# A change to a kernel

A Trainium2 kernel in raw Bass. Each change is traced through the code before it is run; then its result is given, and at the end why.

## The inputs

From the reference program:

~~~python
D_MODEL = 1024
BATCH = 1
SEQ = 512
DEPTH = 1
N_META = 16
ATT_HEADS = 4
ATT_HEAD_DIM = 64
ATT_V_DIM = 2 * ATT_HEAD_DIM
REC_HEADS = 4
REC_DK = 128
REC_DV = 128
ATT_WIDTH = ATT_HEADS * ATT_V_DIM
REC_WIDTH = REC_HEADS * REC_DV
MIX_WIDTH = ATT_WIDTH + REC_WIDTH
COL_SIZES = (
    ATT_HEADS * 2 * ATT_HEAD_DIM,
    ATT_HEADS * 2 * ATT_HEAD_DIM,
    ATT_WIDTH,
    REC_HEADS * REC_DK,
    REC_HEADS * REC_DK,
    REC_WIDTH,
    REC_WIDTH,
)
IN_COLS = sum(COL_SIZES)
SPLIT_POINTS = tuple(int(v) for v in np.cumsum(COL_SIZES)[:-1])
Q_BLOCK = 128
REC_CHUNK = 64
ROPE_THETA = 10000.0
PEER_HEADS = 8
PEER_QUERY_DIM = 256
N_KEYS = 128
N_EXPERTS = N_KEYS * N_KEYS
PEER_TOPK = 16
PEER_BLOCK = 128
EPS = 1e-6
EXPAND = 2
D_MIX = EXPAND * D_MODEL
D_SSD = D_MIX // 2
D_MLA = D_MIX - D_SSD
SSD_HEAD_DIM = 64
SSD_HEADS = D_SSD // SSD_HEAD_DIM
SSD_GROUPS = 2
SSD_HPG = SSD_HEADS // SSD_GROUPS
SSD_STATE = 128
CONV_WIDTH = 4
CHUNK = 128
MLA_HEADS = 8
D_FF = 2816
def setup_inputs(seed=0):
    out = dict(first_inputs(seed))
    for name, value in second_inputs(seed + 1).items():
        if name != "x":
            out[name + "_2"] = value
    return out
def setup_inputs(seed=0):
    import zlib
    import numpy as np
    out = dict(_drawn_inputs(seed))
    spreads = {}
    factors = {'rec_norm_w': 3.631,
     'diff_lambda_k2': 6.195,
     'diff_subln_w': 2.832,
     'final_norm_w': 2.75,
     'norm_ffn1_2': 2.745,
     'conv_b_2': 7.426,
     'd_skip_2': 28.158,
     'ssd_norm_w_2': 9.423,
     'q_norm_w_2': 8.0,
     'kv_norm_w_2': 3.312,
     'mla_norm_w_2': 9.015,
     'norm_ffn2_2': 3.38}
    for name, (base, spread) in spreads.items():
        noise = np.random.default_rng([zlib.crc32(name.encode()), seed]).standard_normal(out[name].shape)
        drawn = base * np.exp(spread * noise) if base else spread * noise
        out[name] = __import__('jax').numpy.asarray(drawn.astype(out[name].dtype))
    for name, factor in factors.items():
        out[name] = (out[name] * factor).astype(out[name].dtype)
    return out
~~~

## The kernel

This version passes the check below. Parts that the changes do not touch are left out, as marked.

~~~python
import math
from contextlib import ExitStack
import concourse.bass as bass
import numpy as np
from concourse import mybir
F32 = mybir.dt.float32
F32R = mybir.dt.float32r
U32 = mybir.dt.uint32
I32 = mybir.dt.int32
ALU = mybir.AluOpType
ACT = mybir.ActivationFunctionType
AX = mybir.AxisListType
P = 128
D = 1024
KC = D // P
T = 512
TT = T // P
# ... lines 18 to 20 left out
BANK = 512
EPS = 1e-6
NEG = -3.0e38
LOWEST = -3.4e38
AH, AHD, AV = 4, 64, 128
RH, RK = 4, 128
SUB = 16
LAM0 = 0.2
PH, TOPK, NK = 8, 16, 128
# ... lines 30 to 32 left out
SH, SHD, SG, SN = 16, 64, 2, 128
HPG = SH // SG
MH, NOPE, ROPE, MV = 8, 64, 32, 128
QKD = NOPE + ROPE
QL, KVL = 384, 256
class Chain:
    def __init__(self, engine, semaphore, start):
        self.engine, self.semaphore, self.count, self.base = engine, semaphore, start, 0
    def link(self, instruction):
        self.count += 1
        instruction.then_inc(self.semaphore, 1)
        self.engine.wait_ge(self.semaphore, self.base + self.count)
class Core:
    def __init__(self, nc, ctx):
        self.nc, self.ctx, self.steps, self.sems = nc, ctx, {}, {}
    def sem(self, name):
        if name not in self.sems:
            self.sems[name] = [self.nc.alloc_semaphore(name=numbered(name)), 0]
        return self.sems[name][0]
# ... lines 52 to 60 left out
class Signal:
    def __init__(self, core, name):
        self.core, self.name, self.handle = core, name, core.sem(name)
        self.base = core.sems[name][1]
    def at(self, n):
        return self.base + n
    def used(self, n):
        self.core.sems[self.name][1] = self.base + n
NAMES = {}
LIMIT = 229344
# ... lines 71 to 73 left out
def sbuf(nc, ctx, name, shape, dtype=F32):
    return ctx.enter_context(nc.sbuf_tensor(numbered(name), shape, dtype))
class Scratch:
    def __init__(self, nc, offset, end=None):
        self.nc, self.offset, self.end = nc, offset, end
    def sbuf(self, name, shape, dtype=F32):
        made = self.nc.alloc_sbuf_tensor_at(numbered(name), shape, dtype, offset=self.offset)
        self.offset += math.prod(shape[1:]) * 4 + 31 & ~31
        assert self.end is None or self.offset <= self.end, (name, self.offset, self.end)
        return made
def psum(nc, ctx, name, shape):
    return ctx.enter_context(nc.psum_tensor(numbered(name), shape, F32))
class Parts:
    def __init__(self, core, ctx, name, shape, scratch=None):
        def own(part):
            return sbuf(core.nc, ctx, part, shape, F32R) if scratch is None else scratch.sbuf(part, shape, F32R)
        self.high = own(f"{name}_high")
        self.low = own(f"{name}_low")
# ... lines 92 to 95 left out
def norm_to_features(core, x, ident, feat, scale, bias=None, meta=None, rstd_out=None, scratch=None, ahead=None):
    nc = core.nc
    first = NM if meta is not None else 0
# ... lines 99 to 102 left out
        sq = own("norm_sq", [P, 2, D])
        ss = own("norm_ss", [P, TT + 1])
        rstd = own("norm_rstd", [P, TT + 1])
        diag = own("norm_diag", [P, TT + 1, P])
        full = own("norm_full", [P, 4, T])
        banks = [psum(nc, ctx, f"norm_bank{i}", [P, BANK]) for i in range(7)]
        mbank = psum(nc, ctx, "norm_meta", [P, KC * NM])
        ss_clear, sq_done, sq_dve, ms_ready, rstd_ready, diag_ready, turned, whole, high, low = [
            Signal(core, f"norm_{n}") for n in ("ss_clear", "sq_done", "sq_dve", "ms_ready", "rstd_ready", "diag_ready",
                                                "turned", "whole", "high", "low")]
# ... lines 113 to 269 left out
    def __init__(self, source, wide, ranges, outs, k0=0, width=P):
        self.source, self.wide, self.ranges, self.outs = source, wide, ranges, outs
        self.k0, self.width = k0, width
def feature_slab(source, b, ranges, first):
    return Slab(source[b], False, ranges, list(range(first, first + len(ranges))))
def token_slabs(source, ranges, first, width=BANK):
    return [Slab(source[:, k:k + 2, :], True, ranges, list(range(first, first + len(ranges))), k, width)
            for k in range(0, KC, 2)]
class Weights:
    RAW = 3
    def __init__(self, core, ctx, name, slabs, rooms=None, ring=2):
        self.slabs, self.n, self.RING = slabs, len(slabs), ring
        if rooms is None:
            self.raw = sbuf(core.nc, ctx, f"{name}_raw", [P, self.RAW, D])
            self.w = Parts(core, ctx, f"{name}_w", [P, self.RING, D])
        else:
            self.raw = rooms[0].sbuf(f"{name}_raw", [P, self.RAW, D])
            self.w = Parts(core, ctx, f"{name}_w", [P, self.RING, D], rooms[1])
        self.arrived = [Signal(core, f"{name}_in{i}") for i in range(self.RAW)]
        self.high, self.low, self.used = [Signal(core, f"{name}_{n}") for n in ("high", "low", "used")]
        self.loaded = self.split = 0
# ... lines 291 to 295 left out
    def load(self, sp, n):
        slab, slot = self.slabs[n], n % self.RAW
        if n >= self.RAW:
            sp.wait_ge(self.low.handle, self.low.at(n - self.RAW + 1))
        dst = self.view(self.raw, slot, slab) if slab.wide else self.raw[:, slot, :]
        sp.dma_start(dst, slab.source).then_inc(self.arrived[slot].handle, 16)
    def split_high(self, act, n):
        ring, size = self.arrived[n % self.RAW], self.taken(self.slabs[n])
# ... lines 304 to 309 left out
        size = self.taken(self.slabs[n])
# ... lines 311 to 313 left out
    def load_first(self, sp):
        for n in range(self.RAW):
            self.load(sp, n)
        self.loaded = self.RAW
    def high_first(self, act):
        for n in range(self.RING):
            self.split_high(act, n)
    def low_first(self, dve):
        for n in range(self.RING):
            self.split_low(dve, n)
        self.split = self.RING
# ... lines 325 to 334 left out
def project(core, feat, weights, moves, beside=None, beside_dve=None, before_moves=None, beside_act=None, beside_pe=None,
            banks_used=8):
    nc = core.nc
    BANKS = banks_used
    slabs = weights.slabs
# ... lines 340 to 342 left out
        out_done, moved = [Signal(core, f"proj_{n}") for n in ("out_done", "moved")]
        low, used, taken = weights.low, weights.used, weights.taken
# ... lines 345 to 411 left out
    slabs, moves = [], []
# ... lines 413 to 427 left out
def projection_and_attention(core, t, dram, feat, weights, moves, gate_at, late_at):
    nc = core.nc
    ACH = 768
    PARTS = 9 * D // ACH
    N_ADA = PARTS * KC
    scale = AHD ** -0.5
# ... lines 434 to 436 left out
    slabs = weights.slabs
# ... lines 438 to 445 left out
    with ExitStack() as ctx:
# ... lines 447 to 462 left out
        turn_bank = psum(nc, ctx, "rot_bank", [P, 2, BANK])
# ... lines 464 to 472 left out
        out_done, moved = [core.sem(f"proj_{n}") for n in ("out_done", "moved")]
        mask_in = core.sem("mask_in")
        scored, max_ready, exp_done, weighed, turned, turned_moved, summed, out_moved = [
            core.sem(f"att_{n}") for n in ("scored", "max", "exp", "weighed", "turned", "turned_moved", "summed", "out_moved")]
        low, used = weights.low, weights.used
# ... lines 478 to 578 left out
            def sums(u):
                h, i = units[u]
                pe.wait_ge(turned_moved, 2 * u + 2)
                v = slice(h * AV, (h + 1) * AV)
                pe.matmul(out_bank, w_meta[:, u % 2, :], t.tm_meta[:, 0, v], start=True, stop=False)
                for j in range(i + 1):
                    last = pe.matmul(out_bank, w_turned[:, u % 2, j, :], t.tm[:, 0, j, v], start=False, stop=(j == i))
                last.then_inc(summed, 1)
# ... lines 587 to 607 left out
            def move(e):
                for dst, rows, cols in moves[e]:
                    last = act.activation(dst, bank_of(e)[rows, cols], ACT.Copy)
                last.then_inc(moved, 1)
# ... lines 612 to 660 left out
        def _(dve):
# ... lines 662 to 683 left out
            def maxima(u):
                for half in range(2):
# ... lines 686 to 688 left out
                    diag = parts[-1][0][:, parts[-1][2] - P:parts[-1][2]]
# ... lines 690 to 718 left out
            for u in range(N):
# ... lines 720 to 724 left out
                modulation(ADA_PLAIN + (N_ADA - ADA_PLAIN) * (u + 1) // N)
# ... lines 726 to 733 stand in the diff
    BR = 4
# ... lines 735 to 741 stand in the diff
        row_i = room.sbuf("row_i", [P, P], I32)
        col_i = room.sbuf("col_i", [P, P], I32)
# ... lines 744 to 761 stand in the diff
        l_done, l_moved, l_copied = [core.sem(f"gla_{n}") for n in ("l_done", "l_moved", "l_copied")]
        k_turned, k_moved, s_summed, s_ready, o_summed = [
            core.sem(f"scan_{n}") for n in ("k_turned", "k_moved", "s_summed", "s_ready", "o_summed")]
# ... lines 765 to 770 stand in the diff
            return slice(0, NM) if m == 0 else slice(NM + (m - 1) * P, NM + m * P)
        def size(m):
            return NM if m == 0 else P
        def values(m):
            return t.tm_meta[:, 1, :] if m == 0 else t.tm[:, 1, m - 1, :]
# ... lines 776 to 785 left out
        @block.sync
# ... lines 787 to 792 stand in the diff
            pool.iota(col_i[:, :], pattern=[[1, P]], base=0, channel_multiplier=0).then_inc(counted, 1)
# ... lines 794 to 797 left out
        def _(act):
            act.activation(k, k, ACT.Sigmoid).then_inc(sigmoids, 1)
            act.activation(q, q, ACT.Silu).then_inc(sigmoids, 1)
            act.activation(t.rg[:, 0:2, :], t.rg[:, 0:2, :], ACT.Silu).then_inc(gates, 1)
            for i in range(2):
                act.activation(sq[:, i * BANK:(i + 1) * BANK], t.mixed[:, i, :], ACT.Square).then_inc(squared, 1)
            def move_gate(u):
                act.wait_ge(gates_done, u + 1)
                act.activation(t.gate[:, u // 2, (u % 2) * BANK:(u % 2 + 1) * BANK], side[1 + u % 2][:, :], ACT.Copy,
                               scale=GATES[u // 2][1]).then_inc(gates_moved, 1)
            def kept(lv, n):
# ... lines 809 to 812 left out
                for at in range(0, P, 2 * b):
                    last = act.activation(pairs[at:at + b, n, :, at + b:at + 2 * b],
                                          l_bank[n % BR][at:at + b, :, at + b:at + 2 * b], ACT.Copy)
                last.then_inc(l_copied, 1)
            def move_keys(m):
# ... lines 818 to 824 stand in the diff
                act.wait_ge(folded, 2 * (LV - 2) + c + 1)
                act.activation(halves(kd[:, :, lo - NM:hi - NM], P // 2, True), halves(k[:, :, lo:hi], P // 2, True), ACT.Copy)\
# ... lines 827 to 830 left out
            act.activation(ss[:, :, 0:4], ss[:, :, 0:4], ACT.Sqrt).then_inc(rstd_ready, 1)
# ... lines 832 to 847 left out
            for n in range(2):
                act.wait_ge(o_summed, n + 1)
                act.activation(t.rec[:, n, :], o_bank[n], ACT.Copy)
                act.activation(sq[:, n * BANK:(n + 1) * BANK], o_bank[n], ACT.Square).then_inc(squared, 1)
# ... lines 852 to 854 left out
            act.activation(ss[:, :, 4:8], ss[:, :, 4:8], ACT.Sqrt).then_inc(rstd_ready, 1)
            act.wait_ge(o_summed, 4)
            act.activation(t.rec[:, 3, :], o_bank[3], ACT.Copy)
            for g in range(4):
                act.wait_ge(turned, g + 1)
# ... lines 860 to 865 stand in the diff
            dve.memset(ones[:, :], 1.0).then_inc(ones_ready, 1)
            dve.wait_ge(counted, 2)
            dve.tensor_tensor(apart_i[:, :], row_i[:, :], col_i[:, :], ALU.bitwise_xor).then_inc(told_apart, 1)
            def mean_squares(part):
# ... lines 870 to 873 left out
                dve.reciprocal(own, own).then_inc(ms_ready, 1)
# ... lines 875 to 910 left out
            def next_gain(j):
                own = gain[j][:, :, 1:] if j == 4 else gain[j]
                two = own.rearrange("p h (m w) -> p h m w", w=2)
# ... lines 914 to 966 left out
            dve.wait_ge(gates, 1)
# ... lines 968 to 970 left out
            for u in range(4):
# ... lines 972 to 978 stand in the diff
                if u >= 2:
                    pe.wait_ge(gates_moved, u - 1)
                col = GATES[u // 2][0] * D + (u % 2) * BANK
                pe.matmul(side[1 + u % 2][:, :], ones[:, :], t.ada_acc[:, col:col + BANK], start=True, stop=True)\
                    .then_inc(gates_done, 1)
            def turn_keys(m):
# ... lines 985 to 989 left out
                if m in (1, 3):
                    pe.wait_ge(k_moved, 1 if m == 1 else 2)
                src = k if m == 0 else kd
                at = span(0) if m == 0 else slice((m - 1) * P, m * P)
                for h in range(RH):
                    last = pe.transpose(side[int(m == 2)][0:size(m), h * RK:(h + 1) * RK], src[:, h, at], t.ident[:, :])
                last.then_inc(k_turned, 1)
            def state_sums(m):
                pe.wait_ge(k_moved, m + 1)
                if m in (1, 3):
# ... lines 1000 to 1006 stand in the diff
                g = lv * TT + n
# ... lines 1008 to 1067 left out
            for u in range(4):
                i, c = u // 2, u % 2
                for f in range(KC):
# ... lines 1071 to 1079 stand in the diff
    END = 54
    with ExitStack() as ctx:
        feat = room.sbuf("mixed_t", [P, KC, W])
        ss = room.sbuf("head_ss", [P, 2, KC])
        banks = [psum(nc, ctx, f"merge_bank{i}", [P, BANK]) for i in range(4)]
        squared, sums, ms_ready, rstd_ready, gates, scaled, turned, moved, out_done = [
# ... lines 1086 to 1094 left out
        def _(act):
# ... lines 1096 to 1108 left out
            for g in range(4):
                act.wait_ge(turned.handle, turned.at(g + 1))
                for f in (2 * g, 2 * g + 1):
                    act.activation(feat[:, f, :], banks[g][:, (f % 2) * W:(f % 2 + 1) * W], ACT.Copy,
                                   scale=t.mixed_scale[:, f:f + 1]).then_inc(moved.handle, 1)
# ... lines 1114 to 1149 left out
        def _(pe):
# ... lines 1151 to 1162 left out
            for u in range(4):
                i, c = u // 2, u % 2
                for k in range(KC):
                    last = pe.matmul(banks[u][:, :], feat[:, k, i * P:(i + 1) * P], w_out[:, c, k, :],
                                     start=(k == 0), stop=(k == KC - 1))
                    if k == KC - 1:
                        last.then_inc(out_done.handle, 1)
                    beside.sums(pe, 18 + 8 * u + k + 1)
            beside.sums(pe, END)
        for s, n in ((squared, 4), (sums, 2), (ms_ready, 1), (rstd_ready, 1), (gates, 1),
# ... lines 1173 to 1207 stand in the diff
    first = 2 * half
    with ExitStack() as ctx:
        sq = room.sbuf("peer_sq", [P, 2, D])
        ss = room.sbuf("peer_ss", [P, 2])
        diag = room.sbuf("peer_diag", [P, 2, P])
        full = room.sbuf("peer_full", [P, 2, 2, W])
        banks = [psum(nc, ctx, f"peer_bank{i}", [P, 2, W]) for i in range(4)]
        row_in, sq_act, sq_dve, ms_ready, rstd_ready, diag_ready, turned, whole, high, low = [
            Signal(core, f"peer_{n}") for n in ("row_in", "sq_act", "sq_dve", "ms_ready", "rstd_ready", "diag_ready2", "turned",
                                                "whole", "high", "low")]
        block = ctx.enter_context(nc.Block(no_gpsimd_drain=True))
        @block.sync
        def _(sp):
# ... lines 1221 to 1228 stand in the diff
        @block.scalar
        def _(act):
            act.activation(sq[:, 0, :], t.x[:, first, :], ACT.Square, accum_out=ss[:, 0:1]).then_inc(sq_act.handle, 1)
            beside.weights(act, 3)
            act.wait_ge(ms_ready.handle, ms_ready.at(1))
            act.activation(ss[:, :], ss[:, :], ACT.Sqrt).then_inc(rstd_ready.handle, 1)
            beside.weights(act, 8)
            for g in range(4):
                act.wait_ge(whole.handle, whole.at(g + 1))
                act.activation(feat.high[:, 2 * g:2 * g + 2, :], full[:, g % 2, :, :], ACT.Copy).then_inc(high.handle, 1)
                beside.weights(act, 9 + 2 * g)
            beside.weights(act, END)
# ... lines 1241 to 1248 stand in the diff
            dve.wait_ge(sq_act.handle, sq_act.at(1))
            dve.wait_ge(sq_dve.handle, sq_dve.at(1))
            chain.link(dve.tensor_scalar(ss[:, :], ss[:, :], 1.0 / D, EPS, ALU.mult, ALU.add))
            dve.reciprocal(ss[:, :], ss[:, :]).then_inc(ms_ready.handle, 1)
# ... lines 1253 to 1256 left out
            last.then_inc(diag_ready.handle, 1)
# ... lines 1258 to 1262 left out
            for g in range(5):
                if g < 4:
# ... lines 1265 to 1270 left out
                    last.then_inc(whole.handle, 1)
                if g >= 1:
                    two = slice(2 * g - 2, 2 * g)
                    dve.wait_ge(high.handle, high.at(g))
                    dve.tensor_tensor(feat.low[:, two, :], full[:, (g - 1) % 2, :, :], feat.high[:, two, :].bitcast(F32),
# ... lines 1276 to 1283 stand in the diff
            pe.wait_ge(diag_ready.handle, diag_ready.at(1))
            for g in range(4):
                for f in (2 * g, 2 * g + 1):
                    for i in range(2):
                        last = pe.matmul(banks[g][:, f % 2, i * P:(i + 1) * P], t.x[:, first + i, f * P:(f + 1) * P],
# ... lines 1289 to 1296 stand in the diff
            s.used(n)
        beside.advance(END)
def peer_scores(core, t, dram, half, feat, weights, keys, keys_in, query, scores, beside, experts):
    nc = core.nc
    W = 2 * P
    QB, RING, PACE = 2 * PH, weights.RING, 7
    END = PACE * QB + 8
    with ExitStack() as ctx:
# ... lines 1305 to 1307 left out
        low, q_done = weights.low, weights.used
        block = ctx.enter_context(nc.Block(no_gpsimd_drain=True))
        @block.sync
        def _(sp):
            if half == 0:
                experts.load(sp, dram)
            for b in range(weights.loaded, QB):
                weights.load(sp, b)
        @block.gpsimd
        def _(pool):
# ... lines 1318 to 1324 stand in the diff
                if b >= 3:
                    act.wait_ge(s_done.handle, s_done.at(b - 2))
                act.activation(query[:, b % 3, :], q_bank[b % 2][:, 0:W], ACT.Copy).then_inc(q_moved.handle, 1)
                if b + RING < QB:
                    weights.split_high(act, b + RING)
                if half == 0 and b == 9:
                    experts.exponentials(act, 0)
# ... lines 1332 to 1338 stand in the diff
                    weights.split_low(dve, b + RING)
                if half == 0 and b >= 5:
# ... lines 1341 to 1344 left out
                dve.tensor_copy(scores[:, at:at + 2 * PH + 1:2 * PH, :], s_bank[b % 2][:, 0:2, :]).then_inc(s_moved.handle, 1)
# ... lines 1346 to 1378 left out
class Alone:
    def gathers(self, pool, k):
        pass
    def dots(self, dve, k):
        pass
    def weights(self, act, k):
        pass
    def sums(self, pe, k):
        pass
    def advance(self, k):
        pass
class Experts:
    RING, UNITS, AHEAD = 6, TT * PH, 2
    SETS = AHEAD + 1
# ... lines 1393 to 1399 stand in the diff
        self.rows = room.sbuf("rows", [P, self.RING, 2 * D])
        self.rows_end = room.offset
        self.hid = room.sbuf("hid", [P, 3, self.RING])
        self.diag = room.sbuf("diag", [P, self.RING, P])
        self.step16 = room.sbuf("step16", [P, TOPK])
        self.s_rest = room.sbuf("s_rest", [P, 2, NK])
        self.top = room.sbuf("top", [P, 2, TOPK])
# ... lines 1407 to 1415 left out
        self.key = room.sbuf("key", [P, 2, TOPK])
# ... lines 1417 to 1423 stand in the diff
            core.sem(f"route_{n}") for n in ("routed", "logits", "exped", "gated")]
        self.dotted, self.diag_ready, self.slot_free, self.added = [
            core.sem(f"slot_{n}") for n in ("dotted", "diag_ready", "free", "added")]
# ... lines 1427 to 1429 left out
    def bank(self, tile):
# ... lines 1431 to 1433 left out
    def load(self, sp, dram):
        sp.dma_start(self.step16[:, :], dram["step16"]).then_inc(self.step_in, 16)
# ... lines 1436 to 1447 left out
    def dots(self, dve, k):
        while self.n_dve < self.upto(k, self.LEAD_DVE):
# ... lines 1450 to 1454 left out
            dve.tensor_tensor_reduce(out=self.rows[:, b, 0:D], in0=self.rows[:, b, 0:D], in1=self.hidden[:, tile, :],
                                     scale=1.0, scalar=0.0, op0=ALU.mult, op1=ALU.add,
                                     accum_out=self.hid[:, 0, b:b + 1]).then_inc(self.dotted, 1)
# ... lines 1458 to 1466 left out
        chain = self.core.chain(act, "act_step")
# ... lines 1468 to 1488 left out
    def sums(self, pe, k):
        while self.n_pe < self.upto(k, 0):
            n = self.n_pe
            b, tile = n % self.RING, n // SLOTS
            pe.wait_ge(self.diag_ready, n + 1)
            if n % SLOTS == 0 and tile >= 2:
                pe.wait_ge(self.added, 1 if tile == 2 else 3)
            for c in range(2):
                last = pe.matmul(self.y[self.bank(tile)][:, c * BANK:(c + 1) * BANK], self.diag[:, b, :],
                                 self.rows[:, b, D + c * BANK:D + (c + 1) * BANK],
                                 start=(n % SLOTS == 0), stop=(n % SLOTS == SLOTS - 1))
            last.then_inc(self.slot_free, 1)
            self.n_pe += 1
# ... lines 1502 to 1504 left out
        self.chain = self.core.chain(dve, "dve_step")
# ... lines 1506 to 1511 left out
    def route_unit(self, unit):
        top, top_i, top_f, best, best_i, soft = self.top, self.top_i, self.top_f, self.best, self.best_i, self.soft
        part_i, part_f, hit, key, cand = self.part_i, self.part_f, self.hit, self.key, self.cand
        SETS, AHEAD = self.SETS, self.AHEAD
# ... lines 1516 to 1541 left out
        flat = cand[:, :, :].rearrange("p a b -> p (a b)")
# ... lines 1543 to 1585 left out
def experts_and_feed_forward(core, t, dram, e, feat, rooms, scale_gate, w_gate, w_up, w_down, next_pieces):
    nc = core.nc
    W = 2 * P
# ... lines 1589 to 1593 left out
    RAW, RING = 3, 2
# ... lines 1595 to 1602 left out
    squares = rooms[0].sbuf("tile_sq", [P, D])
    ss = rooms[0].sbuf("tile_ss", [P, 2])
    turn = rooms[0].sbuf("tile_diag", [P, P])
    full = rooms[0].sbuf("tile_full", [P, 2, 4, P])
# ... lines 1607 to 1615 left out
        last_in, sums, means, roots, normed, turn_ready, turned, whole, high, featured = [
            core.sem(f"tile_{n}") for n in ("last_in", "sums", "means", "roots", "normed", "turn_ready", "turned", "whole",
                                            "high", "featured")]
        w_in = [core.sem(f"early_in{i}") for i in range(RAW)]
        w_high, w_low, used, silu_done, act_full, act_high, act_done, summed, scaled, added = [
            core.sem(f"early_{n}") for n in ("high", "low", "used", "silu", "full", "act_high", "act_done", "summed", "scaled",
                                             "added")]
# ... lines 1623 to 1822 left out
    def __init__(self, block, banks, feat, pieces, ready, turn):
        self.block, self.banks, self.feat, self.pieces, self.ready, self.turn = block, banks, feat, pieces, ready, turn
def mixer_out(core, t, ctx, dram, m, a, act_t, weights, gate, scale, shift, feat, pieces, gap, room, head_room):
    nc = core.nc
    n_blocks, low, used = weights.n, weights.low, weights.used
# ... lines 1828 to 1830 left out
    sq = room.sbuf("out_sq", [P, 2, BANK])
    ss = gap.sbuf("out_ss", [P, 2, TT])
    rstd = gap.sbuf("out_rstd", [P, TT])
    diag = gap.sbuf("out_diag", [P, TT, P])
    full = room.sbuf("out_full", [P, 4, T])
    banks = [psum(nc, ctx, f"out_bank{u}", [P, BANK]) for u in range(2 * TT)]
    summed, scaled, added, squared, means, roots, diags, turned, whole, high, low_done = [
        Signal(core, f"out_{n}") for n in ("summed", "scaled", "added", "squared", "means", "roots", "diags", "turned",
                                           "whole", "high", "low")]
# ... lines 1840 to 1935 left out
        for n, (first, end) in enumerate(groups):
# ... lines 1937 to 1949 left out
        chain = core.chain(dve, "dve_step")
# ... lines 1951 to 1971 left out
        for n, (first, end) in enumerate(groups):
# ... lines 1973 to 2006 left out
    def __init__(self, core, ctx, sources, raw=None):
        self.sources, self.n = sources, len(sources)
        if raw is None:
            self.raw = sbuf(core.nc, ctx, "piece_raw", [P, self.RING, D])
            self.place(core, ctx)
        else:
            self.raw = raw
        self.arrived = [Signal(core, f"piece_in{i}") for i in range(self.RING)]
        self.high_done, self.low_done, self.used = [Signal(core, f"piece_{n}") for n in ("high", "low", "used")]
    def place(self, core, ctx, scratch=None):
        self.w = Parts(core, ctx, "piece_w", [P, self.RING, D], scratch)
    def load(self, sp, p):
        if p >= self.RING:
            sp.wait_ge(self.low_done.handle, self.low_done.at(p - self.RING + 1))
        sp.dma_start(self.raw[:, p % self.RING, :], self.sources[p]).then_inc(self.arrived[p % self.RING].handle, 16)
# ... lines 2022 to 2032 left out
    def load_first(self, sp):
        for p in range(self.RING):
            self.load(sp, p)
    def high_first(self, act):
        for p in range(self.RING):
            self.high(act, p)
    def low_first(self, dve):
        for p in range(self.RING):
            self.low(dve, p)
# ... lines 2042 to 2052 left out
    def __init__(self, core, t, room, w_dram, out):
        self.t, self.w_dram = t, w_dram
        self.w = room.sbuf("rows_w", [P, D])
        self.sq = room.sbuf("rows_sq", [P, 2, BANK])
        self.ss = room.sbuf("rows_ss", [P, 2, TT])
        self.rstd = room.sbuf("rows_rstd", [P, TT])
        self.w_in, self.squared, self.means, self.roots, self.done, self.stored = [
            core.sem(f"rows_{n}") for n in ("w_in", "squared", "means", "roots", "done", "stored")]
        self.chain = lambda dve: core.chain(dve, "dve_step")
        self.rows = out.rearrange("o (t p) d -> p (o t) d", p=P)
    def load(self, sp):
        sp.dma_start(self.w[:, :], self.w_dram.broadcast_to([P, D])).then_inc(self.w_in, 16)
# ... lines 2065 to 2094 left out
def swiglu(core, t, gate, feat=None, first=0, pieces=None, joined=None, room=None, rows=None):
    nc = core.nc
    tiles = range(first, TT)
    W, UNITS = len(tiles) * P, 2 * len(tiles)
# ... lines 2099 to 2439 left out
        def move(act, b):
            act.wait_ge(turned, b + 1)
            src = bank[b % 2][:, :].rearrange("p (c s) -> p c s", c=TT)
            dst = m.x_tok[:, :, b * P:(b + 1) * P] if b < XB else m.b_tok[:, :, b - XB, :]
            act.activation(dst, src, ACT.Copy).then_inc(moved_act, 1)
# ... lines 2445 to 2670 left out
def mla_attention(core, t, dram, m, a, ahead):
# ... lines 2672 to 2675 left out
    SR = 3
    with ExitStack() as ctx:
# ... lines 2678 to 2680 left out
        H = D // SG
# ... lines 2682 to 2712 left out
            def values(u):
                h, i = units[u]
                pe.wait_ge(turned_moved, u + 1)
                if u >= 2:
                    pe.wait_ge(out_moved, u - 1)
                for j in range(i + 1):
                    last = pe.matmul(out_bank[u % 2][:, :], p_turned[:, u % 2, j, :], a.v[:, j, h * MV:(h + 1) * MV],
                                     start=(j == 0), stop=(j == i))
                last.then_inc(summed, 1)
# ... lines 2722 to 2868 left out
def build(nc, dram, out):
    NAMES.clear()
    with ExitStack() as ctx:
# ... lines 2872 to 2881 left out
        with ExitStack() as first:
# ... lines 2883 to 2898 left out
            mixed_at = nc.sbuf_base
            t.mixed = sbuf(nc, first, "mixed", [P, TT, BANK])
            with ExitStack() as proj:
                token_feat = Parts(core, proj, "feat", [P, KC, NT])
                slabs, moves = first_slabs(t, dram)
# ... lines 2904 to 2909 left out
            behind = nc.sbuf_base
# ... lines 2911 to 2949 stand in the diff
            pieces = Pieces(core, ctx, feed_forward_pieces(*ffn1),
                            Scratch(nc, hidden_at - 16 * D, hidden_at).sbuf("piece_raw", [P, Pieces.RING, D]))
# ... lines 2952 to 3046 left out
~~~

## The check

Each version is built for the chip and then run in the instruction-level simulator with its race detector on. The run must end, and the outputs must be finite and agree with the reference within bounds. A version can fail by a data race, a semaphore race, a deadlock, NaN or inf, wrong values, a read of memory that it has not written, or a refusal by the build. The simulator fills memory that was never written with NaN and refuses most reads of bytes that still belong to an earlier tile. The race detector takes semaphore waits and drains, with what follows from them, as order. Queue order serves between TensorE's matmuls and transposes, except in the row-tile case below; on another engine it does not order a compute instruction's write after an earlier compute instruction's read, whatever the distance. It also counts as data races, when nothing orders them, two engines on one PSUM bank and 32-partition quadrant, reads included; two matmuls from different row tiles of one tiling mode into one bank and quadrant; and two Pool instructions in which different Q7 cores both read or both write the same 16 partitions, the cores being counted from each operand's start partition. A wait on an engine's compute instruction covers its earlier compute instructions. Most reads of SBUF or PSUM bytes last written under another tensor's name are refused, padding included.

## Change 1, to the kernel above

~~~diff
--- before.py
+++ after.py
@@ -726,8 +726,9 @@
                 maxima(u)
             weigh(N - 1)
         weights.close()
-def scan_and_merge(core, t, dram, w_out, room, sq):
+def scan_merge_features(core, t, dram, w_out, y, room, tall, flat, spare, sq, feat_parts, hidden, row_w, weights, keys, keys_in):
     nc = core.nc
+    PARTS = ((0, 1), (3, 4), (6, 7))
     GATES = ((2, 0.5), (5, 1.0), (8, 0.5))
     Q, K = 2 * AH, 2 * AH + RH
     LV, OPEN = 7, 5
@@ -735,7 +736,7 @@
     W, W2 = RH * RK, 2 * P
     CHUNK = T // 2
     with ExitStack() as ctx:
-        qe = room.sbuf("qe", [P, RH, T])
+        qe = tall.sbuf("qe", [P, RH, T])
         gain = [t.fm[:, AH:2 * AH, :]]
         for j in range(1, LV + 1):
             gain.append(room.sbuf(f"gain{2 ** j}", [P, RH, (NT if j <= 4 else T) // 2 ** j])[:, :, :])
@@ -744,18 +745,27 @@
         apart_i = room.sbuf("apart_i", [P, P], I32)
         apart = room.sbuf("apart", [P, P])
         beyond = room.sbuf("beyond", [P, OPEN, P])
-        keys = room.sbuf("keys_t", [P, 2, W])
-        ones = room.sbuf("ones", [P, P])
-        ss = room.sbuf("head_ss", [P, 2, KC])
+        keys_t = flat.sbuf("keys_t", [P, 2, W])
+        ones = spare.sbuf("ones", [P, P])
+        norm_w = spare.sbuf("norm_w", [P, 3, KC])
+        ss = spare.sbuf("head_ss", [P, 2, KC])
+        behind = Scratch(nc, t.meta_at + 4 * D, None)
+        tile_sq = behind.sbuf("peer_sq", [P, 2, D])
+        tile_ss = spare.sbuf("peer_ss", [P, 2])
+        diag = behind.sbuf("peer_diag", [P, 2, P])
+        full = behind.sbuf("peer_full", [P, 2, 2, W2])
         kd = t.tm[:, 0, :, :]
         pairs = t.fm[:, 0:TT, 0:W].rearrange("p n (h s) -> p n h s", s=P)
         state = t.fm[:, TT:2 * TT, 0:W].rearrange("p m (h v) -> p m h v", v=RK)
         feat = qe[:, :, :].rearrange("p h (u n) -> p (h u) n", n=W2)
-        side = [psum(nc, ctx, f"side_bank{i}", [P, W]) for i in range(3)]
+        side = [y[0][:, 0:W], y[0][:, W:2 * W], y[1][:, 0:W]]
+        cols = y[1][:, W:W + 6 * KC].rearrange("p (m a f) -> p m a f", a=2, f=KC)
         l_bank = [psum(nc, ctx, f"l_bank{i}", [P, RH, P]) for i in range(BR)]
         o_bank = [bank[:, :, :].rearrange("p h s -> p (h s)") for bank in l_bank]
-        turn_bank = [side[0][:, :], side[1][:, :], side[2][:, :], o_bank[0]]
-        ones_ready, gates_done, gates_moved = [core.sem(f"mod_{n}") for n in ("ones", "gates", "gates_moved")]
+        turn_bank = [side[0], side[1], side[2], o_bank[0]]
+        peer_bank = [l_bank[(g + 1) % BR][:, :, :].rearrange("p (u c) s -> p u (c s)", u=2) for g in range(4)]
+        ones_ready, gates_done, gates_moved, norms_in, cols_done = [
+            core.sem(f"mod_{n}") for n in ("ones", "gates", "gates_moved", "norms_in", "cols")]
         counted, apart_ready, told_apart, sigmoids, keys_ready, queries_ready, folded, last_keys, last_copied, last_queries = [
             core.sem(f"gla_{n}") for n in ("counted", "apart_ready", "told_apart", "sigmoids", "keys_ready", "queries_ready",
                                            "folded", "last_keys", "last_copied", "last_queries")]
@@ -765,6 +775,10 @@
         w_loaded, squared, ms_ready, rstd_ready, gates, scaled, turned, moved, out_done = [
             core.sem(f"merge_{n}") for n in ("w_in", "squared", "ms", "rstd", "gates", "scaled", "turned", "moved",
                                              "out_done")]
+        x_added = core.sem("merge_x_added")
+        row_in, sq_act, sq_dve, tile_ms, tile_rstd, diag_ready, bank_turned, whole, high, low = [
+            core.sem(f"peer_{n}") for n in ("row_in", "sq_act", "sq_dve", "ms", "rstd", "diag_ready2", "turned", "whole",
+                                            "high", "low")]
         block = ctx.enter_context(nc.Block(no_gpsimd_drain=True))
         q, k = t.fm[:, Q:Q + RH, :], t.fm[:, K:K + RH, :]
         def span(m):
@@ -787,6 +801,13 @@
         def _(sp):
             for c in range(2):
                 sp.dma_start(w_out[:, c, :, :], dram["w_out_t"][c]).then_inc(w_loaded, 16)
+            sp.dma_start(norm_w[:, :, :], dram["norms_2"]).then_inc(norms_in, 16)
+            sp.wait_ge(gates_done, 2)
+            sp.dma_start(row_w[:, :], dram["ffn_norm_w"].broadcast_to([P, D])).then_inc(row_in, 16)
+            sp.wait_ge(s_ready, TT)
+            weights.load_first(sp)
+            sp.wait_ge(out_done, 4)
+            sp.dma_start(keys[:, :, :], dram["peer_subkeys"]).then_inc(keys_in.handle, 16)
         @block.gpsimd
         def _(pool):
             pool.iota(row_i[:, :], pattern=[[0, P]], base=0, channel_multiplier=1).then_inc(counted, 1)
@@ -818,7 +839,7 @@
                 act.wait_ge(k_turned, m + 1)
                 if m >= 2:
                     act.wait_ge(s_summed, m - 1)
-                act.activation(keys[0:size(m), m % 2, :], side[int(m == 2)][0:size(m), :], ACT.Copy).then_inc(k_moved, 1)
+                act.activation(keys_t[0:size(m), m % 2, :], side[int(m == 2)][0:size(m), :], ACT.Copy).then_inc(k_moved, 1)
             def last_halves(c):
                 tiles = slice(2 * c, min(2 * c + 2, TT - 1))
                 lo, hi = NM + tiles.start * P, NM + tiles.stop * P
@@ -860,6 +881,14 @@
                 for f in (2 * g, 2 * g + 1):
                     act.activation(feat[:, f, :], turn_bank[g][:, (f % 2) * W2:(f % 2 + 1) * W2], ACT.Copy,
                                    scale=t.mixed_scale[:, f:f + 1]).then_inc(moved, 1)
+            act.wait_ge(x_added, 2)
+            act.activation(tile_sq[:, 0, :], t.x[:, 0, :], ACT.Square, accum_out=tile_ss[:, 0:1]).then_inc(sq_act, 1)
+            act.wait_ge(tile_ms, 1)
+            act.activation(tile_ss[:, :], tile_ss[:, :], ACT.Sqrt).then_inc(tile_rstd, 1)
+            weights.high_first(act)
+            for g in range(4):
+                act.wait_ge(whole, g + 1)
+                act.activation(feat_parts.high[:, 2 * g:2 * g + 2, :], full[:, g % 2, :, :], ACT.Copy).then_inc(high, 1)
         @block.vector
         def _(dve):
             chain = core.chain(dve, "dve_step")
@@ -972,7 +1001,41 @@
                 tile, c = u // 2, u % 2
                 dve.wait_ge(out_done, u + 1)
                 x = t.x[:, tile, c * BANK:(c + 1) * BANK]
-                dve.tensor_tensor(x, x, turn_bank[u], ALU.add)
+                dve.tensor_tensor(x, x, turn_bank[u], ALU.add).then_inc(x_added, 1)
+            dve.wait_ge(x_added, 4)
+            dve.tensor_tensor_reduce(out=tile_sq[:, 1, :], in0=t.x[:, 1, :], in1=t.x[:, 1, :], scale=1.0,
+                                     scalar=0.0, op0=ALU.mult, op1=ALU.add, accum_out=tile_ss[:, 1:2]).then_inc(sq_dve, 1)
+            dve.wait_ge(sq_act, 1)
+            dve.wait_ge(sq_dve, 1)
+            chain.link(dve.tensor_scalar(tile_ss[:, :], tile_ss[:, :], 1.0 / D, EPS, ALU.mult, ALU.add))
+            dve.reciprocal(tile_ss[:, :], tile_ss[:, :]).then_inc(tile_ms, 1)
+            dve.wait_ge(tile_rstd, 1)
+            for i in range(2):
+                last = dve.tensor_scalar(diag[:, i, :], t.ident[:, :], tile_ss[:, i:i + 1], None, ALU.mult)
+            last.then_inc(diag_ready, 1)
+            dve.wait_ge(row_in, 16)
+            for i in range(2):
+                dve.scalar_tensor_tensor(hidden[:, i, :], t.x[:, i, :], tile_ss[:, i:i + 1], row_w[:, :], ALU.mult, ALU.mult)
+            weights.low_first(dve)
+            for g in range(5):
+                if g < 4:
+                    dve.wait_ge(bank_turned, g + 1)
+                    if g >= 2:
+                        dve.wait_ge(low, g - 1)
+                    for f in (2 * g, 2 * g + 1):
+                        last = dve.tensor_scalar(full[:, g % 2, f % 2, :], peer_bank[g][:, f % 2, :], t.ffn_norm[:, f:f + 1],
+                                                 None, ALU.mult)
+                    last.then_inc(whole, 1)
+                if g >= 1:
+                    two = slice(2 * g - 2, 2 * g)
+                    dve.wait_ge(high, g)
+                    dve.tensor_tensor(feat_parts.low[:, two, :], full[:, (g - 1) % 2, :, :],
+                                      feat_parts.high[:, two, :].bitcast(F32), ALU.subtract).then_inc(low, 1)
+            dve.wait_ge(norms_in, 16)
+            dve.wait_ge(cols_done, 1)
+            chain.link(dve.tensor_copy(t.shift[:, :, :], cols[:, :, 0, :]))
+            chain.link(dve.tensor_scalar(t.scale[:, :, :], cols[:, :, 1, :], 1.0, None, ALU.add))
+            chain.link(dve.tensor_tensor(t.scale[:, :, :], t.scale[:, :, :], norm_w[:, :, :], ALU.mult))
         @block.tensor
         def _(pe):
             def gate_row(u):
@@ -1000,7 +1063,7 @@
                     pe.wait_ge(s_ready, 1 if m == 1 else 2)
                 for h in range(RH):
                     w = slice(h * RK, (h + 1) * RK)
-                    last = pe.matmul(side[1 if m == 2 else 2][:, w], keys[0:size(m), m % 2, w], values(m)[:, w],
+                    last = pe.matmul(side[1 if m == 2 else 2][:, w], keys_t[0:size(m), m % 2, w], values(m)[:, w],
                                      start=True, stop=True)
                 last.then_inc(s_summed, 1)
             def level(lv, n):
@@ -1071,9 +1134,26 @@
                     last = pe.matmul(turn_bank[u], feat[:, f, i * P:(i + 1) * P], w_out[:, c, f, :],
                                      start=(f == 0), stop=(f == KC - 1))
                 last.then_inc(out_done, 1)
+            for part, pair_of in enumerate(PARTS):
+                for a, m in enumerate(pair_of):
+                    for f in range(KC):
+                        col = m * D + f * P
+                        last = pe.matmul(cols[:, part, a, f:f + 1], t.ada_acc[:, col:col + P], ones[:, 0:1],
+                                         start=True, stop=True)
+            last.then_inc(cols_done, 1)
+            pe.wait_ge(diag_ready, 1)
+            for g in range(4):
+                for f in (2 * g, 2 * g + 1):
+                    for i in range(2):
+                        last = pe.matmul(peer_bank[g][:, f % 2, i * P:(i + 1) * P], t.x[:, i, f * P:(f + 1) * P], diag[:, i, :],
+                                         start=True, stop=True)
+                last.then_inc(bank_turned, 1)
         for name, n in (("squared", 4), ("ms", 2), ("rstd", 2), ("gates", 1), ("scaled", 3), ("turned", 4), ("moved", KC),
                         ("out_done", 4)):
             Signal(core, f"merge_{name}").used(n)
+        for name, n in (("row_in", 16), ("sq_act", 1), ("sq_dve", 1), ("ms", 1), ("rstd", 1), ("diag_ready2", 1), ("turned", 4),
+                        ("whole", 4), ("high", 4), ("low", 4)):
+            Signal(core, f"peer_{name}").used(n)
 def first_merge(core, t, dram, w_out, half, room, sq, beside):
     nc = core.nc
     W = 2 * P
@@ -1173,35 +1253,7 @@
                      (scaled, 4), (turned, 4), (moved, KC), (out_done, 4)):
             s.used(n)
         beside.advance(END)
-class Modulation:
-    PARTS = ((0, 1), (3, 4), (6, 7))
-    def __init__(self, core, t, dram, room, bank):
-        self.t, self.norms = t, dram["norms_2"]
-        self.cols = bank[:, 0:6 * KC].rearrange("p (m a f) -> p m a f", a=2, f=KC)
-        self.ones = room.sbuf("mod_ones", [P, P])
-        self.norm_w = room.sbuf("norm_w", [P, 3, KC])
-        self.norms_in, self.ones_ready, self.done = [core.sem(f"mod_{n}") for n in ("norms_in", "ones", "cols")]
-    def load(self, sp):
-        sp.dma_start(self.norm_w[:, :, :], self.norms).then_inc(self.norms_in, 16)
-    def ones_set(self, dve):
-        dve.memset(self.ones[:, :], 1.0).then_inc(self.ones_ready, 1)
-    def sums(self, pe):
-        pe.wait_ge(self.ones_ready, 2)
-        for part, pair_of in enumerate(self.PARTS):
-            for a, m in enumerate(pair_of):
-                for f in range(KC):
-                    col = m * D + f * P
-                    last = pe.matmul(self.cols[:, part, a, f:f + 1], self.t.ada_acc[:, col:col + P], self.ones[:, 0:1],
-                                     start=True, stop=True)
-        last.then_inc(self.done, 1)
-    def move(self, dve, chain):
-        t = self.t
-        dve.wait_ge(self.norms_in, 16)
-        dve.wait_ge(self.done, 1)
-        chain.link(dve.tensor_copy(t.shift[:, :, :], self.cols[:, :, 0, :]))
-        chain.link(dve.tensor_scalar(t.scale[:, :, :], self.cols[:, :, 1, :], 1.0, None, ALU.add))
-        chain.link(dve.tensor_tensor(t.scale[:, :, :], t.scale[:, :, :], self.norm_w[:, :, :], ALU.mult))
-def peer_features(core, t, dram, half, feat, room, hidden, row_w, beside, weights, keys, keys_in, modulation=None):
+def peer_features(core, t, dram, half, feat, room, hidden, row_w, beside, weights, keys, keys_in):
     nc = core.nc
     W = 2 * P
     END = 18
@@ -1221,8 +1273,6 @@
             sp.dma_start(row_w[:, :], dram["ffn_norm_w"].broadcast_to([P, D])).then_inc(row_in.handle, 16)
             weights.load_first(sp)
             sp.dma_start(keys[:, :, :], dram["peer_subkeys"]).then_inc(keys_in.handle, 16)
-            if modulation is not None:
-                modulation.load(sp)
         @block.gpsimd
         def _(pool):
             beside.gathers(pool, END)
@@ -1241,8 +1291,6 @@
         @block.vector
         def _(dve):
             chain = core.chain(dve, "dve_step")
-            if modulation is not None:
-                modulation.ones_set(dve)
             dve.tensor_tensor_reduce(out=sq[:, 1, :], in0=t.x[:, first + 1, :], in1=t.x[:, first + 1, :], scale=1.0,
                                      scalar=0.0, op0=ALU.mult, op1=ALU.add, accum_out=ss[:, 1:2]).then_inc(sq_dve.handle, 1)
             beside.dots(dve, 2)
@@ -1276,8 +1324,6 @@
                                       ALU.subtract).then_inc(low.handle, 1)
                 beside.dots(dve, 9 + 2 * g)
             beside.dots(dve, END)
-            if modulation is not None:
-                modulation.move(dve, chain)
         @block.tensor
         def _(pe):
             beside.sums(pe, 6)
@@ -1289,8 +1335,6 @@
                                          diag[:, i, :], start=True, stop=True)
                 last.then_inc(turned.handle, 1)
                 beside.sums(pe, 7 + g)
-            if modulation is not None:
-                modulation.sums(pe)
             beside.sums(pe, END)
         for s, n in ((row_in, 16), (sq_act, 1), (sq_dve, 1), (ms_ready, 1), (rstd_ready, 1), (diag_ready, 1),
                      (turned, 4), (whole, 4), (high, 4), (low, 4)):
@@ -1318,7 +1362,8 @@
             beside.gathers(pool, END)
         @block.scalar
         def _(act):
-            weights.high_first(act)
+            if half == 1:
+                weights.high_first(act)
             for b in range(QB):
                 beside.weights(act, PACE * b + 8)
                 act.wait_ge(q_done.handle, q_done.at(b + 1))
@@ -1332,7 +1377,8 @@
             beside.weights(act, END)
         @block.vector
         def _(dve):
-            weights.low_first(dve)
+            if half == 1:
+                weights.low_first(dve)
             for b in range(QB):
                 beside.dots(dve, PACE * b + 9)
                 if b + RING < QB:
@@ -1393,7 +1439,7 @@
     LEAD_DVE, LEAD_ACT = 2, 1
     SLOTS_ALL = TT * SLOTS
     LOGIT_SLOT = 11
-    def __init__(self, core, ctx, t, hidden, scores, room):
+    def __init__(self, core, t, hidden, scores, room, y):
         self.core, self.t, self.hidden, self.scores = core, t, hidden, scores
         self.start = 0
         self.n_pool = self.n_dve = self.n_act = self.n_pe = 0
@@ -1417,7 +1463,7 @@
         self.experts = room.sbuf("experts", [P, self.SETS, TOPK], U32)
         self.gates = room.sbuf("gates", [P, self.SETS, TOPK])
         self.soft = room.sbuf("soft", [P, 3, TOPK])
-        self.y = [psum(core.nc, ctx, f"peer_y{i}", [P, D]) for i in range(2)]
+        self.y = y
         self.step_in = core.sem("step16_in")
         self.got = [core.sem(f"rows_in{i}") for i in range(self.RING)]
         self.routed, self.logits, self.exped, self.gated = [
@@ -2911,39 +2957,44 @@
             top = LIMIT - 8 * KC * T
             hidden_at = top - 4 * TT * D
             w_out = Scratch(nc, top, LIMIT).sbuf("w_out", [P, 2, KC, BANK])
-            scan_and_merge(core, t, dram, w_out, Scratch(nc, behind, top),
-                           Scratch(nc, t.meta_at, t.meta_at + 4 * D).sbuf("head_sq0", [P, D]))
             one = Scratch(nc, low, mixed_at)
             scores = one.sbuf("scores", [P, TT * 2 * PH, NK])
             rows_at = one.offset
-            e = Experts(core, first, t, Scratch(nc, hidden_at, top).sbuf("hidden", [P, TT, D]), scores, one)
+            merge_sq_at = hidden_at + 4 * (TT - 1) * D
+            y = [psum(nc, first, f"peer_y{i}", [P, D]) for i in range(2)]
+            e = Experts(core, t, Scratch(nc, hidden_at, top).sbuf("hidden", [P, TT, D]), scores, one, y)
             e.table = dram["peer_table"]
-            merge_sq_at = hidden_at + 4 * (TT - 1) * D
-            def half_of(half, beside):
-                if half == 1:
-                    first_merge(core, t, dram, w_out, half, Scratch(nc, behind, hidden_at),
-                                Scratch(nc, merge_sq_at, top).sbuf("head_sq", [P, D]), beside)
-                if half == 0:
-                    room = Scratch(nc, rows_at, e.rows_end)
-                    small = Scratch(nc, behind, hidden_at)
-                else:
-                    room = Scratch(nc, top, LIMIT)
-                    small = Scratch(nc, mixed_at, hidden_at)
-                half_feat = Parts(core, first, "half_feat", [P, KC, 2 * P], room)
-                row_w = (room if half == 0 else small).sbuf("ffn_norm_row", [P, D])
-                keys = small.sbuf("subkeys", [P, 2 * PH, NK])
-                query = small.sbuf("query", [P, 3, 2 * P])
-                slabs = [feature_slab(dram["peer_w_query"], b, [(0, 2 * P)], b) for b in range(2 * PH)]
-                raw_room = room if half == 0 else small
-                weights = Weights(core, first, "query", slabs, (raw_room, room))
-                norm_room = Scratch(nc, room.offset - 4 * 4 * D, room.end)
-                keys_in = Signal(core, "keys_in")
-                modulation = Modulation(core, t, dram, small, e.y[0]) if half == 0 else None
-                peer_features(core, t, dram, half, half_feat, norm_room, e.hidden, row_w, beside, weights, keys, keys_in,
-                              modulation)
-                peer_scores(core, t, dram, half, half_feat, weights, keys, keys_in, query, scores, beside, e)
-            half_of(0, Alone())
-            half_of(1, e)
+            keys_in = Signal(core, "keys_in")
+            def query_slabs():
+                return [feature_slab(dram["peer_w_query"], b, [(0, 2 * P)], b) for b in range(2 * PH)]
+            with ExitStack() as ctx_0:
+                half_feat = Parts(core, ctx_0, "half_feat0", [P, KC, 2 * P], Scratch(nc, rows_at - 8 * KC * 2 * P, rows_at))
+                row_w = Scratch(nc, low + 8 * D, low + 12 * D).sbuf("ffn_norm_row0", [P, D])
+                after = Scratch(nc, hidden_at + 8 * D, top)
+                keys = after.sbuf("subkeys0", [P, 2 * PH, NK])
+                query = Scratch(nc, mixed_at, mixed_at + 8 * BANK).sbuf("query0", [P, 3, 2 * P])
+                early = Scratch(nc, behind, hidden_at)
+                weights = Weights(core, ctx_0, "query", query_slabs(),
+                                  (early, Scratch(nc, e.rows_end - 16 * D, e.rows_end)))
+                scan_merge_features(core, t, dram, w_out, y, Scratch(nc, behind, hidden_at - 1024),
+                                    Scratch(nc, hidden_at + 8 * D, top), Scratch(nc, hidden_at, hidden_at + 8 * D),
+                                    Scratch(nc, hidden_at - 1024, hidden_at),
+                                    Scratch(nc, t.meta_at, t.meta_at + 4 * D).sbuf("head_sq0", [P, D]),
+                                    half_feat, e.hidden, row_w, weights, keys, keys_in)
+                peer_scores(core, t, dram, 0, half_feat, weights, keys, keys_in, query, scores, Alone(), e)
+            first_merge(core, t, dram, w_out, 1, Scratch(nc, behind, hidden_at),
+                        Scratch(nc, merge_sq_at, top).sbuf("head_sq", [P, D]), e)
+            room = Scratch(nc, top, LIMIT)
+            small = Scratch(nc, mixed_at, hidden_at)
+            half_feat = Parts(core, first, "half_feat", [P, KC, 2 * P], room)
+            row_w = small.sbuf("ffn_norm_row", [P, D])
+            keys = small.sbuf("subkeys", [P, 2 * PH, NK])
+            query = small.sbuf("query", [P, 3, 2 * P])
+            weights = Weights(core, first, "query", query_slabs(), (small, room))
+            keys_in = Signal(core, "keys_in")
+            norm_room = Scratch(nc, room.offset - 4 * 4 * D, room.end)
+            peer_features(core, t, dram, 1, half_feat, norm_room, e.hidden, row_w, e, weights, keys, keys_in)
+            peer_scores(core, t, dram, 1, half_feat, weights, keys, keys_in, query, scores, e, e)
             ffn1 = dram["ffn1_w_gate_2"], dram["ffn1_w_up_2"], dram["ffn1_w_down_2"][0]
             rooms = [Scratch(nc, mixed_at, hidden_at), Scratch(nc, low, low + 4 * TT * PH * NK),
                      Scratch(nc, hidden_at, hidden_at + 4 * 2 * D)]
~~~

### Trace

1. The diff in order.
 - Signature: `scan_and_merge` becomes `scan_merge_features`.
 - SBUF: `qe` goes to `tall`, `keys_t` to `flat`, and `ones`, `norm_w`, `ss`, `tile_ss` to `spare`. `tile_sq`, `diag`, `full` go behind `t.meta_at + 4 * D`.
 - PSUM: `side` and `cols` become views of `y`; `peer_bank` views `l_bank`.
 - Semaphores: new `merge_x_added`, the raw `peer_*` set, and `mod_norms_in`/`mod_cols`.
 - SP: DMAs of `norm_w`, `row_w`, three raw slabs, `keys`.
 - ACT, DVE, PE: tile norm, `hidden`, `feat_parts`, first weight splits, modulation columns.
 - `Modulation` is removed, and `peer_features` loses its hooks.
 - `peer_scores` does its first splits only for half 1.
 - `Experts` takes `y`.
 - `build` is laid out anew and calls half 0 and half 1 separately.

2. Space. `tall` runs from `hidden_at + 8 * D` to `top`. With `hidden_at = top - 4 * TT * D`, that is 16384 - 8192 = 8192 bytes. `qe` is 4 * 512 * 4 = 8192, an exact fit. `flat` has 8192 and `keys_t` takes 4096. `spare` has 1024 and takes 512 + 96 + 64 + 32 = 704. `subkeys0` is 16 * 128 * 4 = 8192 in 8192. `query0` takes 3072 of 4096. The w ring is 2 * 2 * 1024 * 4 = 16384 in `16 * D`. The half features are 2 * 8 * 256 * 4 = 16384 in `8 * KC * 2 * P` = 16384. Every closed range fits.

3. PSUM. `y` takes 2 * 4096 bytes, four banks, and `l_bank` takes four, so eight are in use. `side` now occupies both banks of `y[0]` and the first of `y[1]`. `cols` covers fp32 columns 512 to 559 of `y[1]`, its second bank, which no `side` view touches. Does a `start=True` in `cols` harm earlier columns? The Trainium skill's PSUM page says it clears bits and leaves data, and no column accumulates. Harmless.

4. Is `peer_bank` free when PE writes it? `peer_bank[0..3]` is `l_bank[1]`, `[2]`, `[3]`, `[0]`. `l_bank[0]` is `turn_bank[3]`, last read by the DVE add for u = 3. PE waits `diag_ready`, which DVE raises after `dve.wait_ge(x_added, 4)` and after `tile_rstd`. ACT raises `tile_rstd` after its copies of `o_bank`. Both readers are covered.

5. Tile statistics. ACT waits `x_added` 2, meaning u = 0 and 1, both halves of tile 0, then squares tile 0. DVE waits 4 and reduces tile 1. `sq_act` and `sq_dve` are awaited before the `tensor_scalar`, which is linked before `reciprocal`. `tile_ms` goes to ACT `Sqrt`, and `tile_rstd` comes back before `diag` and `hidden` read `tile_ss`. Each same-engine dependency has a wait.

6. Feature loop. g = 0: DVE writes `full` slot 0, ACT copies to `high`. g = 1: slot 1, then `high >= 1` and the low part of group 0. g = 2: `low >= 1` precedes reuse of slot 0, and ACT's read is covered by `high >= 1`. g = 3 waits `low >= 2`. g = 4 only subtracts after `high >= 4`. All groups finish and no slot is overrun.

7. Where does `row_w` land? At `low + 8 * D` to `low + 12 * D`. SP waits `gates_done` 2, which follows the two matmuls over columns 2D to 3D of `t.ada_acc` (`GATES[0][0]` is 2). The offsets match `ada_acc` starting at `low`, though its allocation line is left out. Does this damage `PARTS`? They read parts 0, 1, 3, 4, 6, 7, and only part 2 is overwritten.

8. On the same layout, `half_feat0` at `low + 16384` to `low + 32768` lies over parts 4 to 7, of which the `cols` matmuls still read 4, 6 and 7. ACT's first write to `feat_parts.high` waits `whole` 1, which needs `bank_turned` 1, which PE raises after the `cols` matmuls. That wait covers the earlier PE instructions, and DVE's low writes come later still. This close overlap is ordered.

9. `scores` covers the same bytes. For half 0 it takes rows b and b + 16, at most row 31, so it stays in `low` to `low + 16384`. It misses the features and hits `row_w` only in the next block, after `hidden` has read it.

10. `subkeys0` overwrites `qe`, which is also `feat`. SP waits `out_done` 4, the last PE read of `feat`; PE had waited on ACT's writes through `moved`. `hidden` tile 0 overwrites `keys_t`, whose PE readers precede `out_done`. Ordered.

11. The raw slabs. `early` starts at `behind`, and the DMAs write 12288 bytes. `room` holds the gains there: 4224 + 2112 + 1056 + 528 + 256 + 128 + 64 = 8368. Then come four 512-byte index tiles to 10416, then `beyond` to 12976. So the gains, `apart` and the start of `beyond` are overwritten after `s_ready` reaches TT = 4. Is any of them read later? Four state sums m = 0..3 match four `s_ready` steps. For m = 1 to 3 `turn_keys` takes keys after folding (`last_keys`, `kd`), so on this structure those states likely come after the level work on DVE. The gain and mask reading lines (875 to 910, 914 to 966) are left out. The printed ACT `kept` copies only `l_bank` into `pairs`. Nothing printed reads these bytes later; a residual doubt stays.

12. The w ring at `e.rows_end - 16 * D`. The old half 0 room ran from `rows_at` for 16384 + 4096 + 12288 + 16384 = 49152 bytes, exactly `rows_end`, so w sat at the same address and held nothing needed by half 1. ACT now writes it after `tile_ms`, past DVE's `out_done` 4 wait; DVE writes after `tile_rstd`. Earlier readers are behind those waits.

13. The scratch at `t.meta_at + 4 * D` is 8192 + 1024 + 4096 = 13312 bytes. The lines placing `t.meta_at` are left out, so overlap with live data cannot be excluded. In time, its first write follows `out_done` 2, by which the scan operands have been consumed.

14. `query0` uses `mixed_at` to `+ 4096`, which is `t.mixed` tiles 0 and 1 (2048 bytes each). Half 1 needs tiles 2 and 3, which survive.

15. Weights protocol. `load_first` sets `loaded` 3 at trace time; `high_first` and `low_first` split slabs 0 and 1, and `low_first` sets `split` 2. `peer_scores` half 0 skips those and starts loading at 3 with `low` 1 awaited. Nothing is split twice.

16. Semaphores. The new `ms` and `rstd` names are separate from the later `ms_ready` and `rstd_ready`. Shared names are advanced by `used`: 16 for `row_in`, 4 for `turned`, and so on. `ones_ready` 2 was needed only with the second memset, which is removed; `ones` is now the scan's own, whose `gate_row` products already completed. SP's chain `gates_done`, `s_ready`, `out_done` depends on no later DMA, so no cycle appears.

17. `t.shift` and `t.scale` read `cols` after `cols_done`, with `norms_in` 16 and linked steps. Same formula as before.

18. No certain fault was found. The riskiest access is the raw slab DMA over the gains and masks, closed by `sp.wait_ge(s_ready, TT)` as far as printed lines show. Next is the scratch behind `meta_at`. If either failed, the form would be a data race, or a refused read of bytes last written under another tensor's name. The forecast is a pass.

Verdict before the run: it passes the check (chance of passing: 77 in 100).

### Result

The version passed the check.

## Why change 1 passed

A near version failed with a data race:

~~~text
RaceCondition: Single-core race (core 0)
READ(subkeys_5894) without proper synchronization with prior op WRITE(subkeys_5894) that updates keys_in to 32, but this READ only waited on keys_in >= 16. The prior op is SDMA packets on HWDGE queue of SP (qSPDynamicHW) engines 0,1,2,3,4,5,6,7,8,9,10,11,12,13,14,15 (#68 on engine 0).
Prior Instruction I-5910 :  SP DMACopy out=[dt.float32@subkeys_5894_set:[[2048, 128], [1, 2048]]] in=[dt.float32@in_peer_subkeys_set:[[2048, 128], [1, 2048]]] queue=qSPDynamicHW mode=Copy oob_is_err=True cce_op=AluOpType.bypass single_packet=False ant_dge_precooked=True  update:S[keys_in]+=16
[cut]
~~~

From that version to this one:

~~~diff
--- before.py
+++ after.py
@@ -2992,4 +2992,5 @@
             query = small.sbuf("query", [P, 3, 2 * P])
             weights = Weights(core, first, "query", query_slabs(), (small, room))
+            keys_in = Signal(core, "keys_in")
             norm_room = Scratch(nc, room.offset - 4 * 4 * D, room.end)
             peer_features(core, t, dram, 1, half_feat, norm_room, e.hidden, row_w, e, weights, keys, keys_in)
~~~

The easiest place to break was the reuse of semaphore `keys_in` by two loads. Half 0 loads `subkeys0` with `.then_inc(keys_in.handle, 16)`, and half 1 loads `subkeys` on the same semaphore. `Signal.__init__` takes its base once, from `core.sems[name][1]`, and `at(n)` returns `self.base + n`. The line that holds is the second `keys_in = Signal(core, "keys_in")`. It makes a fresh base after half 0, so half 1 waits for 32.

The near version lacks only that line. The object from half 0, with base 0, reaches the second `peer_scores`. Its wait for 16 is already met by the first load. The message says exactly this: the write of `subkeys_5894` "updates keys_in to 32", while the read "only waited on keys_in >= 16". The reader is likely a score matmul, as the message names no reading instruction. The wait and the `used` call for `keys_in` are not printed; the message and the pass imply them.

Before the change, `half_of` built a new `Signal` on each call. Unrolling it made that an explicit line. The rule comes from the code (a frozen base) and the message. The Trainium skill's DMA page adds that only the full increment of the DMA in question means its data has landed.

On a chip. No chip run of this version is shown, and a pass in the simulator leaves that open.

The trace in hindsight. The forecast was right. One step is false in its numbers: step 11 leaves out the padding that `Scratch.sbuf` adds with `+ 31 & ~31`. The 528-byte gain takes 544 bytes, so the gains end at 8384, the index tiles at 10432 and `beyond` at 12992. The 12288 bytes of raw slabs still end inside `beyond`, so the conclusion of the step does not change. The trace did not test what the near version broke: step 10 orders the overwrite by `subkeys0`, and step 16 goes through semaphores without `keys_in`, so the second `Signal` was never examined. Steps 5, 6, 8 and 15 close their risks on printed lines, and the sums of steps 12 and 13 hold (49152, 13312). Step 11 rested on left-out gain and mask readers, step 13 on the unseen `t.meta_at`, step 7 on the unseen start of `ada_acc`, and step 9 on the unseen `at`. The pass settles those doubts for the simulator.

To carry over. When a helper called once per half is unrolled, check that each object which fixes a semaphore base at construction is still built anew for the second use. Compute the second wait's absolute value against the increments already made.
